# A change to a kernel

A Trainium2 kernel in Tile for eight cores. Each change is traced through the code before it is run; then its result is given, and at the end why.

## The inputs

From the reference program:

~~~python
D_MODEL = 1024
BATCH = 1
SEQ = 1024
DEPTH = 1
CHUNK = 64
N_MIXERS = 4
EPS = 1e-6
D_FF = 2816
NEG_INF = -1e30
HGRN_HEADS = 8
HGRN_HEAD_DIM = D_MODEL // HGRN_HEADS
GLA_HEADS = 4
GLA_KEY_DIM = D_MODEL // 2
GLA_VALUE_DIM = D_MODEL
GLA_HEAD_K = GLA_KEY_DIM // GLA_HEADS
GLA_HEAD_V = GLA_VALUE_DIM // GLA_HEADS
GLA_GATE_RANK = 16
GLA_GATE_NORMALIZER = 16.0
ATTN_HEADS = 16
ATTN_HEAD_DIM = D_MODEL // ATTN_HEADS
LEFT_CHUNKS = 8
BAND = (LEFT_CHUNKS + 1) * CHUNK
REL_CLIP = 2 * CHUNK
N_REL = REL_CLIP + CHUNK
LRU_WIDTH = D_MODEL
LRU_HEADS = 4
LRU_BLOCK = LRU_WIDTH // LRU_HEADS
CONV_WIDTH = 4
LRU_C = 8.0
kernel_name = 'hybrid_chunk_causal_encoder'
_drawn_inputs = setup_float32
def setup_float32(seed: int = 0) -> dict:
    key = jax.random.key(0)
    keys = iter(jax.random.split(key, 32))
    def normal(shape, scale):
        return scale * jax.random.normal(next(keys), shape, jnp.float32)
    n_a, n_b, n_c, n_d = [len(range(m, DEPTH, N_MIXERS)) for m in range(N_MIXERS)]
    d = D_MODEL
    a0 = jax.random.uniform(next(keys), (n_d, LRU_WIDTH), jnp.float32, minval=0.9, maxval=0.999)
    return {
        'x': normal((BATCH, SEQ, d), 1.0),
        'ffn_w_gate_up': normal((DEPTH, 2, d, 2 * D_FF), d ** -0.5),
        'ffn_w_down': normal((DEPTH, 2, D_FF, d), D_FF ** -0.5),
        'norm_gains': 1.0 + normal((DEPTH, 3, d), 0.02),
        'final_norm_gain': 1.0 + normal((d,), 0.02),
        'hgrn_w_in': normal((n_a, d, 4 * d), d ** -0.5),
        'hgrn_lower_bound_logits': normal((DEPTH + 1, d), 0.5),
        'hgrn_norm_gain': 1.0 + normal((n_a, HGRN_HEAD_DIM), 0.02),
        'hgrn_w_out': normal((n_a, d, d), d ** -0.5),
        'gla_w_in': normal((n_b, d, 2 * GLA_KEY_DIM + 2 * GLA_VALUE_DIM), d ** -0.5),
        'gla_w_gate_down': normal((n_b, d, GLA_GATE_RANK), d ** -0.5),
        'gla_w_gate_up': normal((n_b, GLA_GATE_RANK, GLA_KEY_DIM), GLA_GATE_RANK ** -0.5),
        'gla_gate_bias': normal((n_b, GLA_KEY_DIM), 0.1),
        'gla_norm_gain': 1.0 + normal((n_b, GLA_HEAD_V), 0.02),
        'gla_w_out': normal((n_b, GLA_VALUE_DIM, d), GLA_VALUE_DIM ** -0.5),
        'attn_w_qkv': normal((n_c, d, 3 * d), d ** -0.5),
        'attn_rel_bias': normal((n_c, ATTN_HEADS, N_REL), 0.1),
        'attn_w_out': normal((n_c, d, d), d ** -0.5),
        'lru_w_in': normal((n_d, d, 2 * LRU_WIDTH), d ** -0.5),
        'lru_conv_w': normal((n_d, CONV_WIDTH, LRU_WIDTH), CONV_WIDTH ** -0.5),
        'lru_conv_b': normal((n_d, LRU_WIDTH), 0.02),
        'lru_w_a': normal((n_d, LRU_HEADS, LRU_BLOCK, LRU_BLOCK), LRU_BLOCK ** -0.5),
        'lru_b_a': normal((n_d, LRU_WIDTH), 0.02),
        'lru_w_x': normal((n_d, LRU_HEADS, LRU_BLOCK, LRU_BLOCK), LRU_BLOCK ** -0.5),
        'lru_b_x': normal((n_d, LRU_WIDTH), 0.02),
        'lru_lambda': jnp.log(a0) - jnp.log1p(-a0),
        'lru_w_out': normal((n_d, LRU_WIDTH, d), LRU_WIDTH ** -0.5),
    }
def setup_float32(seed=0):
    import zlib
    import numpy as np
    out = dict(_drawn_inputs(seed))
    spreads = {}
    factors = {'norm_gains': 3.004, 'final_norm_gain': 2.703, 'hgrn_norm_gain': 5.301}
    for name, (base, spread) in spreads.items():
        noise = np.random.default_rng([zlib.crc32(name.encode()), seed]).standard_normal(out[name].shape)
        drawn = base * np.exp(spread * noise) if base else spread * noise
        out[name] = __import__('jax').numpy.asarray(drawn.astype(out[name].dtype))
    for name, factor in factors.items():
        out[name] = (out[name] * factor).astype(out[name].dtype)
    return out
def setup_inputs():
    return {k: jnp.asarray(v).astype(jnp.bfloat16) for k, v in setup_float32(0).items()}
~~~

## The kernel

This version passes the check below.

~~~python
import numpy as np
import concourse.bass as bass
from concourse import mybir
BF = mybir.dt.bfloat16
F32 = mybir.dt.float32
I32 = mybir.dt.int32
U8 = mybir.dt.uint8
ALU = mybir.AluOpType
ACT = mybir.ActivationFunctionType
D = 1024
DFF = 2816
TS = [256, 256, 256, 256]
BASE = [sum(TS[:i]) for i in range(len(TS))]
TM = max(TS)
NB = len(TS)
OFF = [b // 8 for b in BASE]
EPS = 1e-6
QH = DFF // 4
MAGIC = 0x5F3759DF
MXB = 1024 // TM
TB = TM // 8
PK = 128 // TB
NCM = TM // 128
def input_shard_spec():
    return {}
def _tables():
    s = np.arange(32)[:, None]
    t = np.arange(32)[None, :]
    masks = [(s == t)]
    for lev in range(5):
        h = 1 << lev
        masks.append(((s // h) % 2 == 0) & (t // h == s // h + 1))
    m = np.concatenate([np.tile(x.astype(np.float32), (4, 1)) for x in masks], axis=1)
    p = np.arange(128)
    comb = (p[:, None] % TB == p[None, :] % TB).astype(np.float32)
    return np.concatenate([np.eye(128, dtype=np.float32), m, comb], axis=1)
class Flow:
    def __init__(self):
        self.t, self.tasks, self.ev = 0.0, [], {}
    def add(self, prio, gen):
        self.tasks.append([prio, len(self.tasks), 0.0, None, gen])
    def set(self, name, delay=0.0):
        self.ev[name] = self.t + delay
    def run(self):
        while self.tasks:
            best, soon = None, None
            for k in self.tasks:
                at = k[2]
                if k[3] is not None:
                    if k[3] not in self.ev:
                        continue
                    at = max(at, self.ev[k[3]])
                if at <= self.t + 1e-9:
                    if best is None or (k[0], k[1]) < (best[0], best[1]):
                        best = k
                elif soon is None or at < soon:
                    soon = at
            if best is None:
                assert soon is not None, [k[3] for k in self.tasks]
                self.t = soon
                continue
            try:
                w = next(best[4])
                if isinstance(w, str):
                    best[3] = w
                else:
                    best[3], best[2] = None, self.t + (w or 0.0)
            except StopIteration:
                self.tasks.remove(best)
def kernel(tc, ins, outs):
    nc = tc.nc
    G = [list(range(8))]
    x = ins["x"][0]
    wgu = ins["ffn_w_gate_up"][0]
    wdn = ins["ffn_w_down"][0]
    gains = ins["norm_gains"][0]
    w_in = ins["hgrn_w_in"][0]
    w_out = ins["hgrn_w_out"][0]
    lbl = ins["hgrn_lower_bound_logits"]
    hng = ins["hgrn_norm_gain"]
    fng = ins["final_norm_gain"]
    out = outs[0][0]
    tab = nc.inline_tensor(_tables(), name="tab")
    pid = nc.partition_id([mybir.EngineType.SP, mybir.EngineType.Activation])
    qi = pid % 4
    gi = pid // 4
    sp = nc.sync
    fl = Flow()
    def mm(o, lhsT, rhs, start, stop, **kw):
        nc.tensor.matmul(o, lhsT=lhsT, rhs=rhs, start=start, stop=stop, **kw)
        fl.t += max(int(np.prod(rhs.shape[1:])), 48) / 1950.0
    def tr(o, i, idn):
        nc.tensor.transpose(o, i, idn)
        fl.t += 0.066
    with (
        tc.sbuf_pool(name="const", bufs=1) as cp,
        tc.sbuf_pool(name="w", bufs=1) as wp,
        tc.sbuf_pool(name="act8", bufs=2) as a8,
        tc.sbuf_pool(name="mid", bufs=2) as md,
        tc.sbuf_pool(name="mx", bufs=MXB) as mx,
        tc.psum_pool(name="pmm", bufs=3) as pmm,
        tc.psum_pool(name="pacc", bufs=1) as pacc,
        tc.psum_pool(name="pmix", bufs=2) as pmix,
        tc.psum_pool(name="ptp", bufs=2) as ptp,
    ):
        def newton(r, ss, shape):
            newton_(r, ss, shape, 1.0 / D, EPS)
        def newton_(r, ss, shape, mul, add):
            p, n = shape
            t = md.tile([128, n], F32, name=f"nt{n}")
            y = md.tile([128, n], F32, name=f"ny{n}")
            a = md.tile([128, n], F32, name=f"na{n}")
            t, y, a = t[0:p, :], y[0:p, :], a[0:p, :]
            nc.vector.tensor_scalar(t, ss, mul, add, ALU.mult, ALU.add)
            nc.vector.tensor_scalar(a.bitcast(I32), t.bitcast(I32), 1, None, ALU.arith_shift_right)
            nc.vector.tensor_scalar(y.bitcast(I32), a.bitcast(I32), -1.0, float(MAGIC), ALU.mult, ALU.add)
            for c, dst in ((-3.0, y), (-12.0, r)):
                if n == 1:
                    nc.vector.scalar_tensor_tensor(a, y, t, y, ALU.mult, ALU.mult)
                else:
                    nc.vector.tensor_tensor(a, y, y, ALU.mult)
                    nc.vector.tensor_tensor(a, a, t, ALU.mult)
                nc.vector.scalar_tensor_tensor(dst, a, c, y, ALU.add, ALU.mult)
        xs = [wp.tile([128, 2048], BF, name=f"xs{i}", tag=f"xs{i}") for i in range(2)]
        xtile = {}
        n = 0
        for b in range(NB):
            v = x[BASE[b]:BASE[b] + TS[b], :].rearrange("(t g) d -> t g d", g=2)
            for i in range(TS[b] // 256):
                xtile[b, i] = (xs[n // 2][:, n % 2 * D:n % 2 * D + D], v[i * 128:(i + 1) * 128, bass.ds(gi, 1), :])
                n += 1
        def load_x(b, i, q):
            dst, src = xtile[b, i]
            q.dma_start(out=dst, in_=src[:, 0, :])
        wf = {}
        for f in range(2):
            wa = wp.tile([128, 8, 512], BF, name=f"wa{f}")
            wb = wp.tile([128, 8, 896], BF, name=f"wb{f}")
            wd = wp.tile([128, 6, D], BF, name=f"wd{f}")
            wf[f] = (wa, wb, wd)
        def ffn_loads(f):
            wa, wb, wd = wf[f]
            def cols(dst, lo, n, hf):
                return dst, wgu[f].rearrange("(k p) n -> p k n", p=128)[:, :, bass.ds(qi * QH + (hf * DFF + lo), n)]
            gu = [cols(wa[:, :, hf * 256:hf * 256 + 256], 0, 256, hf) for hf in range(2)]
            gu += [cols(wb[:, :, hf * 384:hf * 384 + 384], 256, 384, hf) for hf in range(2)]
            gu += [cols(wb[:, :, 768 + hf * 64:832 + hf * 64], 640, 64, hf) for hf in range(2)]
            dn = [(wd[:, 2 * i:2 * i + n, :], wdn[f][bass.ds(qi * QH + i * 256, n * 128), :].rearrange("(c p) n -> p c n", p=128))
                  for i, n in ((0, 2), (1, 2), (2, 1))]
            dn.append((wd[64:128, 5, :], wdn[f][bass.ds(qi * QH + 640, 64), :]))
            return gu, dn
        def wcol(f, c, hf):
            wa, wb, _ = wf[f]
            if c < 2:
                return wa[:, :, hf * 256 + c * 128:hf * 256 + c * 128 + 128]
            if c < 5:
                return wb[:, :, hf * 384 + (c - 2) * 128:hf * 384 + (c - 1) * 128]
            return wb[:, :, 768:896]
        xk = list(xtile)
        load_x(*xk[0], sp)
        load_x(*xk[1], nc.scalar)
        gp = nc.gpsimd
        tabf = cp.tile([128, 128 + 192 + 128], F32, name="tabf")
        gp.dma_start(tabf[:], tab[:])
        rows = cp.tile([32, 128], BF, name="rows")
        nc.vector.memset(rows[:], 0.0)
        gp.dma_start(rows[0:24, :], gains.rearrange("a (k p) -> (a k) p", p=128))
        rows2 = cp.tile([2, 128], BF, name="rows2")
        hg = cp.tile([128, 128], BF, name="hg")
        gp.dma_start(hg[:], hng[:, :].to_broadcast([128, 128]))
        gf = cp.tile([128, D // PK], BF, name="gf")
        for q in range(PK):
            gp.dma_start(gf[q * TB:(q + 1) * TB, :], fng[q * (D // PK):(q + 1) * (D // PK)].unsqueeze(0).to_broadcast([TB, D // PK]))
        gp.tensor_scalar(gf[:], gf[:], 1.0 / 16.0, None, ALU.mult)
        gu0, dn0 = ffn_loads(0)
        for dst, src in gu0[0:4]:
            sp.dma_start(out=dst, in_=src)
        for dst, src in gu0[4:6] + dn0:
            sp.dma_start(out=dst, in_=src)
        for k in xk[2:]:
            load_x(*k, sp)
        sp.dma_start(out=rows2[:], in_=lbl[:, bass.ds(pid * 128, 128)])
        xown = cp.tile([128, D], BF, name="xown")
        for b in range(NB):
            n = TS[b] // 8
            sp.dma_start(out=xown[OFF[b]:OFF[b] + n, :], in_=x[bass.ds(pid * n + BASE[b], n), :])
        win_t = wp.tile([128, 4096], BF, name="win", tag="win")
        win = win_t[:].rearrange("p (k n) -> p k n", k=8)
        for j in range(4):
            sp.dma_start(out=win[:, :, j * 128:(j + 1) * 128],
                         in_=w_in.rearrange("(k p) n -> p k n", p=128)[:, :, bass.ds(pid * 128 + j * D, 128)])
        wo = []
        chain = []
        def wload(dst, src):
            i = sp.dma_start(out=dst, in_=src)
            if len(chain) >= 3:
                tc.add_manual_dep(i.ins, chain[-3].ins.name, mybir.DependencyInfo(mybir.DependencyClass.Sync, mybir.DependencyReason.DATA))
            chain.append(i)
        for hf in range(2):
            t = wp.tile([128, 4096], BF, name=f"wo{hf}", tag=f"wo{hf}")
            v = t[:].rearrange("p (h n) -> p h n", h=8)
            for q in range(2):
                wload(v[:, 4 * q:4 * q + 4, :], w_out.rearrange("(h p) n -> p h n", p=128)[:, 4 * q:4 * q + 4, hf * 512:(hf + 1) * 512])
            wo.append(v)
        for dst, src in sum(ffn_loads(1), []):
            wload(dst, src)
        ident = cp.tile([128, 128], BF, name="ident")
        nc.vector.tensor_copy(ident[:], tabf[:, 0:128])
        half = cp.tile([128, 128], BF, name="half")
        nc.vector.tensor_scalar(half[:], tabf[:, 0:128], 0.5, None, ALU.mult)
        ones = cp.tile([128, 128], BF, name="ones")
        nc.vector.memset(ones[:], 1.0)
        mdiag = cp.tile([128, 32], F32, name="mdiag")
        gp.tensor_copy(mdiag[:], tabf[:, 128:160])
        mlev = cp.tile([128, 5, 4, 32], U8, name="mlev")
        for c in range(4):
            gp.tensor_copy(mlev[:, :, c, :], tabf[:, 160:320].rearrange("p (l t) -> p l t", l=5))
        hgs = cp.tile([128, 128], F32, name="hgs")
        gt = cp.tile([128, 32], F32, name="gt")
        lbt = cp.tile([128, 8], F32, name="lbt")
        fa, fb, na, nb1 = (lbt[:, i:i + 1] for i in (2, 3, 4, 5))
        amat = []
        for b in range(MXB):
            a = cp.tile([128, NCM, 128], BF, name=f"amat{b}")
            gp.memset(a[:], 0.0)
            amat.append(a)
        xTo = cp.tile([128, 8, 128], BF, name="xTo")
        def consts0():
            rp = ptp.tile([128, 32], BF, name="rp", tag="tp")
            tr(rp[:], rows[:], ident[0:32, 0:32])
            nc.vector.tensor_scalar(gt[:, 0:24], rp[:, 0:24], 1.0 / 16.0, None, ALU.mult)
            yield 0
        def consts():
            yield "gu00"
            rp = ptp.tile([128, 2], BF, name="rp2", tag="tp")
            tr(rp[:], rows2[:], ident[0:2, 0:2])
            nc.vector.tensor_copy(gt[:, 24:26], rp[:])
            nc.vector.tensor_tensor(lbt[:, 0:1], gt[:, 24:25], gt[:, 25:26], ALU.subtract)
            nc.scalar.activation(lbt[:, 1:2], lbt[:, 0:1], ACT.Tanh, scale=0.5)
            nc.vector.tensor_scalar(lbt[:, 2:3], lbt[:, 1:2], -0.25, 0.25, ALU.mult, ALU.add)
            nc.vector.tensor_scalar(lbt[:, 3:4], lbt[:, 1:2], 0.25, 0.75, ALU.mult, ALU.add)
            nc.vector.tensor_scalar(lbt[:, 4:5], lbt[:, 1:2], 0.25, -0.25, ALU.mult, ALU.add)
            nc.vector.tensor_scalar(lbt[:, 5:6], lbt[:, 1:2], -0.25, 0.25, ALU.mult, ALU.add)
            nc.vector.tensor_scalar(hgs[:], hg[:], float(np.sqrt(128.0) / 16.0), None, ALU.mult)
            tp = ptp.tile([128, 8, 128], BF, name="tpo", tag="tp")
            for k in range(8):
                tr(tp[:, k, :], xown[:, k * 128:(k + 1) * 128], ident[:])
            nc.scalar.copy(xTo[:], tp[:])
        hT_of, recv_of = {}, {}
        def xprep(b):
            th = TS[b] // 2
            if b:
                yield f"hT{b - 1}"
                yield 0.011 * TS[b - 1]
            hp = a8.tile([128, 4 * TM], BF, name="hT", tag="hT")
            hT = hp[:, 0:8 * th].rearrange("p (k t) -> p k t", k=8)
            hT_of[0, b] = lambda k: hT[:, k, :]
            for i in range(th // 128):
                t = xtile[b, i][0]
                st = md.tile([128, 2], F32, name="st", bufs=4)
                sq = md.tile([128, D], BF, name="sq", bufs=1)
                nc.scalar.activation(sq[:], t, ACT.Square, accum_out=st[:, 0:1])
                newton(st[:, 1:2], st[:, 0:1], (128, 1))
                xn = md.tile([128, D], BF, name="xn")
                nc.vector.tensor_scalar(xn[:], t, st[:, 1:2], None, ALU.mult)
                yield 4.0 if b == 0 else 2.0
                tp = ptp.tile([128, 8, 128], BF, name="tpx", tag="tp")
                for k in range(8):
                    tr(tp[:, k, :], xn[:, k * 128:(k + 1) * 128], ident[:])
                dst = hT[:, :, i * 128:(i + 1) * 128]
                nc.vector.tensor_tensor(dst[:, 0:5, :], tp[:, 0:5, :], gt[:, 0:5].unsqueeze(2).to_broadcast([128, 5, 128]), ALU.mult)
                for k in range(5, 8):
                    nc.scalar.activation(dst[:, k, :], tp[:, k, :], ACT.Copy, scale=gt[:, k:k + 1])
            fl.set(f"hT{b}", 0.5)
        def ffn(f, b):
            th = TS[b] // 2
            yield f"hT{b}" if f == 0 else f"h2{b}"
            hT = hT_of[f, b]
            wd = wf[f][2]
            hid = md.tile([128, 6, TM // 2], BF, name="hid", bufs=2)
            for c in range(6):
                p = pmm.tile([128, 2, 256], F32, name="pgu", tag="mm")
                for hf in range(2 if c < 5 else 1):
                    for k in range(8):
                        mm(p[:, hf, 0:th], wcol(f, c, hf)[:, k, :], hT(k), k == 0, k == 7)
                sg = md.tile([128, 256], BF, name="sg")
                if c < 5:
                    nc.scalar.activation(sg[:, 0:th], p[:, 0, 0:th], ACT.Silu)
                    nc.vector.tensor_tensor(hid[:, c, 0:th], sg[:, 0:th], p[:, 1, 0:th], ALU.mult)
                else:
                    nc.scalar.activation(sg[64:128, 0:th], p[0:64, 0, 0:th], ACT.Silu)
                    nc.vector.tensor_tensor(hid[64:128, c, 0:th], sg[64:128, 0:th], p[64:128, 0, 0:th], ALU.mult)
                yield 0
            fl.set(f"gu{f}{b}")
            part_t = a8.tile([128, 4 * TM], BF, name="part", tag="part")
            part = part_t[:, 0:8 * th].rearrange("p (s d t) -> p s d t", s=8, d=8)
            nd = 512 // th
            for d2 in range(8 // nd):
                pd = pmm.tile([128, nd, th], F32, name="pd", tag="mm")
                for c in range(6):
                    lo = 0 if c < 5 else 64
                    for d1 in range(nd):
                        dc = d2 * nd + d1
                        mm(pd[:, d1, :], wd[lo:128, c, dc * 128:(dc + 1) * 128], hid[lo:128, c, 0:th], c == 0 and d1 == 0, c == 5 and d1 == nd - 1)
                    if c == 2:
                        yield 0
                dst = part[:, :, d2 * nd:(d2 + 1) * nd, :].rearrange("p s d t -> p d s t")
                src = pd[:].rearrange("p d (s t) -> p d s t", s=8)
                if d2 % 2:
                    nc.scalar.copy(dst, src)
                else:
                    nc.vector.tensor_copy(dst, src)
                if d2 < 8 // nd - 1:
                    yield 0
            recv = a8.tile([128, 4 * TM], BF, name="recv", tag="recv")
            rv = recv[:, 0:8 * th].rearrange("p (r n) -> p r n", r=8)
            with tc.collective(replica_groups=G, shared_outs=[rv], sems=1) as cc:
                inc = cc.remote_dma_broadcast_einops(rv, part.rearrange("p s d t -> p s (d t)"), remote_sem=cc.sems[0],
                                                     rearrange="R p S n -> S p R n")
                cc.wait_inc(cc.sems[0], inc, acquire=[rv])
            recv_of[f, b] = rv
            fl.set(f"recv{f}{b}", 3.8 if TS[b] == 512 else 3.2)
        def reduce_parts(f, b, first):
            tb = TS[b] // 8
            rv = recv_of[f, b].rearrange("p (g r) (d t) -> p g r d t", g=2, d=8)
            acc_t = pacc.tile([128, 512], F32, name="acc", tag="acc")
            acc = acc_t[:, 0:8 * tb].rearrange("p (d t g) -> p d g t", d=8, g=2)
            if first is not None:
                mm(acc, ident[:], first.rearrange("p d (t g) -> p d g t", g=2), True, False)
            for r in range(4):
                mm(acc, (half if f == 0 else ident)[:], rv[:, :, r, :, :].rearrange("p g d t -> p d g t"), first is None and r == 0, r == 3)
            return acc_t[:, 0:8 * tb].rearrange("p (d t) -> p d t", d=8)
        x2T = cp.tile([128, 8, 128], F32, name="x2T")
        hag_of, ro_of = {}, {}
        def normT(src, tb, gidx, dst, split=False):
            sq = md.tile([128, 512], BF, name="sqT")
            sqv = sq[:, 0:8 * tb].rearrange("p (k t) -> p k t", k=8)
            xg = md.tile([128, 512], F32, name="xg", bufs=1)
            xgv = xg[:, 0:8 * tb].rearrange("p (k t) -> p k t", k=8)
            with tc.high_priority():
                nc.scalar.activation(sqv, src, ACT.Square)
                nc.vector.tensor_tensor(xgv, src, gt[:, gidx * 8:gidx * 8 + 8].unsqueeze(2).to_broadcast([128, 8, tb]), ALU.mult)
            yield 1.0
            ss = ptp.tile([128, tb], F32, name="ss", tag="tp")
            with tc.high_priority():
                for k in range(8):
                    mm(ss[:], ones[:], sqv[:, k, :], k == 0, k == 7)
                r = md.tile([128, tb], F32, name=f"nr{tb}")
                newton(r[:], ss[:], (128, tb))
                if split:
                    for g in range(2):
                        nc.vector.tensor_tensor(dst[:, 4 * g, :, :], xgv.rearrange("p d (t g) -> p d t g", g=2)[:, :, :, g],
                                                r[:].rearrange("p (t g) -> p t g", g=2)[:, :, g].unsqueeze(1).to_broadcast([128, 8, tb // 2]),
                                                ALU.mult)
                        cp3 = nc.scalar.copy if g else nc.vector.tensor_copy
                        cp3(dst[:, 4 * g + 1:4 * g + 4, :, :].rearrange("p s d t -> p s (d t)"),
                            dst[:, 4 * g, :, :].rearrange("p d t -> p (d t)").unsqueeze(1).to_broadcast([128, 3, 4 * tb]))
                else:
                    nc.vector.tensor_tensor(dst, xgv, r[:].unsqueeze(1).to_broadcast([128, 8, tb]), ALU.mult)
        def reduce1(b):
            yield f"recv0{b}"
            tb = TS[b] // 8
            c0 = OFF[b]
            a = reduce_parts(0, b, xTo[:, :, c0:c0 + tb])
            ho = md.tile([128, 512], BF, name="ho")
            hv = ho[:, 0:8 * tb].rearrange("p (d t) -> p d t", d=8)
            for w in normT(a, tb, 1, hv):
                yield w
            nc.scalar.copy(x2T[:, :, c0:c0 + tb], a)
            hag = a8.tile([128, 8 * TM], BF, name="hag", tag="hag", bufs=2)
            hgv = hag[:, 0:64 * tb].rearrange("p (d r t) -> p d r t", d=8, r=8)
            with tc.collective(replica_groups=G, shared_outs=[hgv], sems=1) as cc:
                inc = cc.remote_dma_broadcast_einops(hgv, hv, remote_sem=cc.sems[0], repeat="R p d t -> S p d R t")
                cc.wait_inc(cc.sems[0], inc, acquire=[hgv])
            hag_of[b] = hag[:, 0:64 * tb].rearrange("p (d t) -> p d t", d=8)
            fl.set(f"hag{b}", 6.5 if tb == 64 else 5.0)
        pj = {}
        def proj(b):
            yield f"hag{b}"
            T = TS[b]
            NC = T // 128
            hag = hag_of[b]
            ps = {}
            for nm, j in (("f", 1), ("q", 0)):
                p = pmm.tile([128, 512], F32, name=f"p{nm}", tag="mm")
                for k in range(8):
                    mm(p[:, 0:T], win[:, k, j * 128:(j + 1) * 128], hag[:, k, :], k == 0, k == 7)
                    if k == 3:
                        yield 0
                ps[nm] = p[:, 0:T]
                if nm == "f":
                    th = mx.tile([128, TM], F32, name="th")[:, 0:T]
                    nc.scalar.activation(th, ps["f"], ACT.Tanh, scale=0.5)
                    kk = mx.tile([128, TM], BF, name="kk")[:, 0:T]
                    nc.vector.tensor_scalar(kk, th, na, nb1, ALU.mult, ALU.add)
                    kG = mx.tile([128, TM], BF, name="kG")[:, 0:T]
                    nc.scalar.activation(kG, th, ACT.Identity, scale=na, bias=nb1)
                    nc.vector.tensor_scalar(th, th, fa, fb, ALU.mult, ALU.add)
                    fg = th
                yield 0
            qs = mx.tile([128, TM], BF, name="qs")[:, 0:T]
            nc.scalar.activation(qs, ps["q"], ACT.Silu)
            qF = mx.tile([128, TM], BF, name="qF")[:, 0:T]
            nc.vector.tensor_tensor(qF, qs, fg, ALU.mult)
            v = mx.tile([128, NCM, 128], BF, name="v")
            gg = mx.tile([128, NCM, 128], BF, name="gg")
            pj[b] = [fg, kk, kG, qs, qF, v, gg]
            fl.set(f"kq{b}", 1.2)
            for c2 in range(NC // 2):
                p = pmm.tile([128, 2, 256], F32, name="pvg", tag="mm")
                for c1 in range(2):
                    c = c2 * 2 + c1
                    for k in range(8):
                        mm(p[:, c1, :], hag[:, k, c * 128:(c + 1) * 128], win[:, k, 256:512], k == 0, k == 7)
                    yield 0
                nc.scalar.copy(v[:, 2 * c2:2 * c2 + 2, :], p[:, :, 0:128])
                sl = mx.tile([128, 2, 128], F32, name="sl")
                nc.scalar.activation(sl[:], p[:, :, 128:256], ACT.Silu)
                gp.tensor_tensor(gg[:, 2 * c2:2 * c2 + 2, :], sl[:], hgs[:].unsqueeze(1).to_broadcast([128, 2, 128]), ALU.mult)
            fl.set(f"vg{b}", 1.0)
        state = {"S": None}
        def mixer(b):
            T = TS[b]
            NC = T // 128
            yield f"kq{b}"
            fg, kk, kG, qs, qF, v, gg = pj[b]
            am_t = mx.tile([128, NCM, 32], BF, name="am")
            am = am_t[:, 0:NC, :]
            A = amat[b % MXB]
            def blocks32(dst, kt, qt):
                for c in range(NC):
                    for j in range(4):
                        o = c * 128 + j * 32
                        nc.tensor.matmul(dst[32 * j:32 * j + 32, c, :], lhsT=kt[:, o:o + 32], rhs=qt[:, o:o + 32], start=True, stop=True,
                                         tile_position=(0, 32 * j))
                        fl.t += 0.025
            p = pmix.tile([128, 4, 32], F32, name="psc", tag="mix")
            blocks32(p, kk, qs)
            nc.vector.tensor_tensor(am, p[:, 0:NC, :], mdiag[:].unsqueeze(1).to_broadcast([128, NC, 32]), ALU.mult)
            P = fg
            dl = 1.1 if T == 512 else 0.8
            for lev in range(7):
                h = 1 << lev
                nb = T // (2 * h)
                if lev < 5:
                    p = pmix.tile([128, 4, 32], F32, name="psc", tag="mix")
                    blocks32(p, kG, qF)
                elif lev == 5:
                    p = pmix.tile([128, 4, 32], F32, name="ps5", tag="mix")
                    for c in range(NC):
                        for m in range(2):
                            o = c * 128 + 64 * m
                            nc.tensor.matmul(p[64 * m:64 * m + 32, c, :], lhsT=kG[:, o:o + 32], rhs=qF[:, o + 32:o + 64], start=True,
                                             stop=True, tile_position=(0, 64 * m))
                            fl.t += 0.025
                else:
                    p = pmix.tile([128, 4, 64], F32, name="ps6", tag="mix")
                    for c in range(NC):
                        o = c * 128
                        nc.tensor.matmul(p[0:64, c, :], lhsT=kG[:, o:o + 64], rhs=qF[:, o + 64:o + 128], start=True, stop=True,
                                         tile_position=(0, 0))
                        fl.t += 0.033
                P2 = P.rearrange("p (n two) -> p n two", two=2)
                q4 = qF.rearrange("p (n two h) -> p n two h", two=2, h=h)
                k4 = kG.rearrange("p (n two h) -> p n two h", two=2, h=h)
                nc.vector.tensor_tensor(q4[:, :, 1, :], q4[:, :, 1, :], P2[:, :, 0:1].to_broadcast([128, nb, h]), ALU.mult)
                nc.vector.tensor_tensor(k4[:, :, 0, :], k4[:, :, 0, :], P2[:, :, 1:2].to_broadcast([128, nb, h]), ALU.mult)
                Pn = mx.tile([128, TM // (2 * h)], F32, name=f"P{lev}")[:, 0:nb]
                nc.vector.tensor_tensor(Pn, P2[:, :, 0], P2[:, :, 1], ALU.mult)
                P = Pn
                if lev < 5:
                    nc.vector.copy_predicated(am, mlev[:, lev, 0:NC, :], p[:, 0:NC, :])
                    if lev == 4:
                        for j in range(4):
                            nc.scalar.copy(A[32 * j:32 * j + 32, 0:NC, 32 * j:32 * j + 32], am[32 * j:32 * j + 32, :, :])
                elif lev == 5:
                    for m in range(2):
                        nc.scalar.copy(A[64 * m:64 * m + 32, 0:NC, 64 * m + 32:64 * m + 64], p[64 * m:64 * m + 32, 0:NC, :])
                else:
                    nc.scalar.copy(A[0:64, 0:NC, 64:128], p[0:64, 0:NC, :])
                yield dl
            yield f"vg{b}"
            tk = ptp.tile([128, 4, 128], BF, name="tk", tag="tp")
            for c in range(NC):
                tr(tk[:, c, :], kG[:, c * 128:(c + 1) * 128], ident[:])
            kT = mx.tile([128, NCM, 128], BF, name="kT")
            nc.scalar.copy(kT[:, 0:NC, :], tk[:, 0:NC, :])
            po = pmm.tile([128, 4, 128], F32, name="po", tag="mm")
            So = state["S"]
            U = pmix.tile([128, 4, 128], F32, name="U", tag="mix")
            yield 0.6
            for c in range(NC):
                mm(U[:, c, :], kT[:, c, :], v[:, c, :], True, True)
            for c in range(NC):
                So = state["S"]
                mm(po[:, c, :], A[:, c, :], v[:, c, :], True, So is None)
                if So is not None:
                    Sb = mx.tile([128, 128], BF, name="Sb", bufs=4)
                    nc.vector.tensor_copy(Sb[:], So[:])
                    mm(po[:, c, :], qF[:, c * 128:(c + 1) * 128], Sb[:], False, True)
                if not (b == NB - 1 and c == NC - 1):
                    Sn = mx.tile([128, 128], F32, name="Sn", bufs=4)
                    if So is None:
                        nc.vector.tensor_copy(Sn[:], U[:, c, :])
                    else:
                        nc.vector.scalar_tensor_tensor(Sn[:], So[:], P[:, c:c + 1], U[:, c, :], ALU.mult, ALU.add)
                    state["S"] = Sn
                yield 0.3
            fl.set(f"state{b}")
            osq = mx.tile([128, 128], BF, name="osq")
            oss = mx.tile([128, 8], F32, name="oss")
            for c in range(NC):
                nc.scalar.activation(osq[:], po[:, c, :], ACT.Square, accum_out=oss[:, c:c + 1])
            newton_(oss[:, 4:4 + NC], oss[:, 0:NC], (128, NC), 1.0, 128.0 * 128.0 * EPS)
            og = mx.tile([128, NCM, 128], BF, name="og")
            for c in range(NC):
                nc.vector.scalar_tensor_tensor(og[:, c, :], po[:, c, :], oss[:, 4 + c:5 + c], gg[:, c, :], ALU.mult, ALU.mult)
            yield 3.0
            to = ptp.tile([128, 512], BF, name="to", tag="tp")
            for c in range(NC):
                tr(to[:, c * 128:(c + 1) * 128], og[:, c, :], ident[:])
            oT = mx.tile([128, TM], BF, name="oT")
            nc.scalar.copy(oT[:, 0:T], to[:, 0:T])
            ro = mx.tile([128, TM], BF, name="ro")[:, 0:T].rearrange("p (r t) -> p r t", r=8)
            with tc.collective(replica_groups=G, shared_outs=[ro], sems=1) as cc:
                inc = cc.remote_dma_broadcast_einops(ro, oT[:, 0:T].rearrange("p (s t) -> p s t", s=8), remote_sem=cc.sems[0],
                                                     rearrange="R p S n -> S p R n")
                cc.wait_inc(cc.sems[0], inc, acquire=[ro])
            ro_of[b] = ro
            fl.set(f"ro{b}", 4.5)
        def outproj(b):
            yield f"ro{b}"
            tb = TS[b] // 8
            acc_t = pacc.tile([128, 512], F32, name="acc", tag="acc")
            acc = acc_t[:, 0:8 * tb].rearrange("p (d t) -> p d t", d=8)
            for dc in range(8):
                for r in range(8):
                    mm(acc[:, dc, :], wo[dc // 4][:, r, (dc % 4) * 128:(dc % 4) * 128 + 128], ro_of[b][:, r, :], r == 0, r == 7)
                yield 0
            x2 = x2T[:, :, OFF[b]:OFF[b] + tb]
            nc.vector.tensor_tensor(x2, acc, x2, ALU.add)
            yield 0.8
            hd = md.tile([128, 8, 8, TB // 2], BF, name="hd", bufs=1)[:, :, :, 0:tb // 2]
            for w in normT(x2, tb, 2, hd, split=True):
                yield w
            h2 = a8.tile([128, 4 * TM], BF, name="h2", tag="h2")
            hv = h2[:, 0:32 * tb].rearrange("p (r n) -> p r n", r=8)
            with tc.collective(replica_groups=G, shared_outs=[hv], sems=1) as cc:
                inc = cc.remote_dma_broadcast_einops(hv, hd.rearrange("p s d t -> p s (d t)"), remote_sem=cc.sems[0],
                                                     rearrange="R p S n -> S p R n")
                cc.wait_inc(cc.sems[0], inc, acquire=[hv])
            hw = hv.rearrange("p r (d t) -> p r d t", d=8)
            hT_of[1, b] = lambda k: hw[:, :, k, :]
            fl.set(f"h2{b}", 6.8)
        def final(b):
            yield f"recv1{b}"
            tb = TS[b] // 8
            pk = 128 // tb
            kp = 8 // pk
            a = reduce_parts(1, b, None)
            z = md.tile([128, 8, TB], BF, name="z", bufs=1)[:, :, 0:tb]
            nc.vector.scalar_tensor_tensor(z, a, 0.5, x2T[:, :, OFF[b]:OFF[b] + tb], ALU.mult, ALU.add)
            yield 0.6
            tp = ptp.tile([128, 512], BF, name="tpz", tag="tp")
            for k in range(8):
                m = k // kp * tb
                nc.tensor.transpose(tp[m:m + tb, (k % kp) * 128:(k % kp) * 128 + 128], z[:, k, :], ident[:], tile_position=(0, m))
                fl.t += 0.066
            fs = md.tile([128, 2], F32, name="fs")
            zs = md.tile([128, 512], BF, name="sqT")
            nc.scalar.activation(zs[:, 0:kp * 128], tp[:, 0:kp * 128], ACT.Square, accum_out=fs[:, 0:1])
            yield 0.6
            ss = ptp.tile([128, 1], F32, name="ssz", tag="tp")
            mm(ss[:], tabf[:, 320:448], fs[:, 0:1], True, True)
            newton(fs[:, 1:2], ss[:], (128, 1))
            y = md.tile([128, 512], BF, name="y", bufs=1)
            nc.vector.scalar_tensor_tensor(y[:, 0:kp * 128], tp[:, 0:kp * 128], fs[:, 1:2], gf[:], ALU.mult, ALU.mult)
            yall = a8.tile([128, 8, TB * 8], BF, name="yall", tag="yall", bufs=2)
            with tc.collective(replica_groups=G, shared_outs=[yall[:]], sems=1) as cc:
                inc = cc.remote_dma_broadcast_einops(yall[:], y[:, 0:kp * 128], remote_sem=cc.sems[0], repeat="R p n -> S p R n")
                cc.wait_inc(cc.sems[0], inc, acquire=[yall[:]])
            for q in range(pk):
                (sp if q % 2 == 0 else gp).dma_start(
                    out=out[BASE[b]:BASE[b] + TS[b], q * kp * 128:(q + 1) * kp * 128].rearrange("(r t) d -> t r d", t=tb),
                    in_=yall[q * tb:(q + 1) * tb, :, :])
        with tc.manual_schedule(engines={mybir.EngineType.PE}):
            for b in range(NB):
                fl.add(0 if b == 0 else 1, xprep(b))
                fl.add(4, ffn(0, b))
                fl.add(2, reduce1(b))
                fl.add(3.5, proj(b))
                fl.add(3, mixer(b))
                fl.add(3.2, outproj(b))
                fl.add(5, ffn(1, b))
                fl.add(3.3, final(b))
            fl.add(1, consts())
            fl.add(0, consts0())
            fl.run()
~~~

## The check

Each version is built for the chip and then run in the instruction-level simulator with its race detector on. The run must end, and the outputs must be finite and agree with the reference within bounds. A version can fail by a data race, a semaphore race, a deadlock, NaN or inf, wrong values, a read of memory that it has not written, or a refusal by the build. The simulator fills memory that was never written with NaN and refuses most reads of bytes that still belong to an earlier tile. Tile gives a tile its slot at its first write; tiles of one tag take their slots in the order in which the code first writes them, while other ready work may be reordered; a deadlock over slots is found when the kernel is built. The race detector takes semaphore waits and drains, with what follows from them, as order. Queue order serves between TensorE's matmuls and transposes, except in the row-tile case below; on another engine it does not order a compute instruction's write after an earlier compute instruction's read, whatever the distance. It also counts as data races, when nothing orders them, two engines on one PSUM bank and 32-partition quadrant, reads included; two matmuls from different row tiles of one tiling mode into one bank and quadrant; and two Pool instructions in which different Q7 cores both read or both write the same 16 partitions, the cores being counted from each operand's start partition. A wait on an engine's compute instruction covers its earlier compute instructions. Most reads of SBUF or PSUM bytes last written under another tensor's name are refused, padding included.

## Change 1, to the kernel above

~~~diff
--- before.py
+++ after.py
@@ -17,6 +17,7 @@
 EPS = 1e-6
 QH = DFF // 4
 MAGIC = 0x5F3759DF
+RS = -0.3125
 MXB = 1024 // TM
 TB = TM // 8
 PK = 128 // TB
@@ -86,8 +87,9 @@
     gi = pid // 4
     sp = nc.sync
     fl = Flow()
+    gate_mm = [None]
     def mm(o, lhsT, rhs, start, stop, **kw):
-        nc.tensor.matmul(o, lhsT=lhsT, rhs=rhs, start=start, stop=stop, **kw)
+        gate_mm[0] = nc.tensor.matmul(o, lhsT=lhsT, rhs=rhs, start=start, stop=stop, **kw)
         fl.t += max(int(np.prod(rhs.shape[1:])), 48) / 1950.0
     def tr(o, i, idn):
         nc.tensor.transpose(o, i, idn)
@@ -103,24 +105,25 @@
         tc.psum_pool(name="pmix", bufs=2) as pmix,
         tc.psum_pool(name="ptp", bufs=2) as ptp,
     ):
-        def newton(r, ss, shape):
-            newton_(r, ss, shape, 1.0 / D, EPS)
-        def newton_(r, ss, shape, mul, add):
+        def rsqrt(r, t, shape, add=None):
             p, n = shape
-            t = md.tile([128, n], F32, name=f"nt{n}")
-            y = md.tile([128, n], F32, name=f"ny{n}")
-            a = md.tile([128, n], F32, name=f"na{n}")
-            t, y, a = t[0:p, :], y[0:p, :], a[0:p, :]
-            nc.vector.tensor_scalar(t, ss, mul, add, ALU.mult, ALU.add)
+            y = md.tile([128, n], F32, name=f"ny{n}")[0:p, :]
+            a = md.tile([128, n], F32, name=f"na{n}")[0:p, :]
+            if add is not None:
+                u = md.tile([128, n], F32, name=f"nt{n}")[0:p, :]
+                nc.vector.tensor_scalar(u, t, add, None, ALU.add)
+                t = u
             nc.vector.tensor_scalar(a.bitcast(I32), t.bitcast(I32), 1, None, ALU.arith_shift_right)
             nc.vector.tensor_scalar(y.bitcast(I32), a.bitcast(I32), -1.0, float(MAGIC), ALU.mult, ALU.add)
-            for c, dst in ((-3.0, y), (-12.0, r)):
-                if n == 1:
-                    nc.vector.scalar_tensor_tensor(a, y, t, y, ALU.mult, ALU.mult)
-                else:
-                    nc.vector.tensor_tensor(a, y, y, ALU.mult)
-                    nc.vector.tensor_tensor(a, a, t, ALU.mult)
-                nc.vector.scalar_tensor_tensor(dst, a, c, y, ALU.add, ALU.mult)
+            if n == 1:
+                nc.vector.scalar_tensor_tensor(a, y, t, y, ALU.mult, ALU.mult)
+            else:
+                nc.vector.tensor_tensor(a, y, y, ALU.mult)
+                nc.vector.tensor_tensor(a, a, t, ALU.mult)
+            w = md.tile([128, n], F32, name=f"nw{n}")[0:p, :]
+            nc.vector.scalar_tensor_tensor(w, a, -4.2, a, ALU.add, ALU.mult)
+            nc.vector.scalar_tensor_tensor(w, w, 7.0, a, ALU.add, ALU.mult)
+            nc.vector.scalar_tensor_tensor(r, w, -7.0, y, ALU.add, ALU.mult)
         xs = [wp.tile([128, 2048], BF, name=f"xs{i}", tag=f"xs{i}") for i in range(2)]
         xtile = {}
         n = 0
@@ -158,20 +161,21 @@
             return wb[:, :, 768:896]
         xk = list(xtile)
         load_x(*xk[0], sp)
-        load_x(*xk[1], nc.scalar)
         gp = nc.gpsimd
         tabf = cp.tile([128, 128 + 192 + 128], F32, name="tabf")
-        gp.dma_start(tabf[:], tab[:])
+        nc.scalar.dma_start(out=tabf[:, 0:128], in_=tab[:, 0:128])
+        gp.dma_start(tabf[:, 128:448], tab[:, 128:448])
         rows = cp.tile([32, 128], BF, name="rows")
         nc.vector.memset(rows[:], 0.0)
-        gp.dma_start(rows[0:24, :], gains.rearrange("a (k p) -> (a k) p", p=128))
+        nc.scalar.dma_start(out=rows[0:24, :], in_=gains.rearrange("a (k p) -> (a k) p", p=128))
         rows2 = cp.tile([2, 128], BF, name="rows2")
         hg = cp.tile([128, 128], BF, name="hg")
         gp.dma_start(hg[:], hng[:, :].to_broadcast([128, 128]))
         gf = cp.tile([128, D // PK], BF, name="gf")
         for q in range(PK):
             gp.dma_start(gf[q * TB:(q + 1) * TB, :], fng[q * (D // PK):(q + 1) * (D // PK)].unsqueeze(0).to_broadcast([TB, D // PK]))
-        gp.tensor_scalar(gf[:], gf[:], 1.0 / 16.0, None, ALU.mult)
+        gff = cp.tile([128, D // PK], F32, name="gff")
+        load_x(*xk[1], nc.scalar)
         gu0, dn0 = ffn_loads(0)
         for dst, src in gu0[0:4]:
             sp.dma_start(out=dst, in_=src)
@@ -190,26 +194,37 @@
             sp.dma_start(out=win[:, :, j * 128:(j + 1) * 128],
                          in_=w_in.rearrange("(k p) n -> p k n", p=128)[:, :, bass.ds(pid * 128 + j * D, 128)])
         wo = []
-        chain = []
-        def wload(dst, src):
-            i = sp.dma_start(out=dst, in_=src)
-            if len(chain) >= 3:
-                tc.add_manual_dep(i.ins, chain[-3].ins.name, mybir.DependencyInfo(mybir.DependencyClass.Sync, mybir.DependencyReason.DATA))
-            chain.append(i)
         for hf in range(2):
             t = wp.tile([128, 4096], BF, name=f"wo{hf}", tag=f"wo{hf}")
-            v = t[:].rearrange("p (h n) -> p h n", h=8)
-            for q in range(2):
-                wload(v[:, 4 * q:4 * q + 4, :], w_out.rearrange("(h p) n -> p h n", p=128)[:, 4 * q:4 * q + 4, hf * 512:(hf + 1) * 512])
-            wo.append(v)
-        for dst, src in sum(ffn_loads(1), []):
-            wload(dst, src)
+            wo.append(t[:].rearrange("p (h n) -> p h n", h=8))
+        SYNC = mybir.DependencyInfo(mybir.DependencyClass.Sync, mybir.DependencyReason.DATA)
+        gate = {}
+        def late_loads():
+            yield "gate"
+            chain = [gate["ins"], gate["ins"]]
+            jobs = []
+            for hf in range(2):
+                for q in range(2):
+                    jobs.append((wo[hf][:, 4 * q:4 * q + 4, :],
+                                 w_out.rearrange("(h p) n -> p h n", p=128)[:, 4 * q:4 * q + 4, hf * 512:(hf + 1) * 512]))
+            gu1, dn1 = ffn_loads(1)
+            for dst, src in gu1[0:4]:
+                jobs += [(dst[:, 4 * q:4 * q + 4, :], src[:, 4 * q:4 * q + 4, :]) for q in range(2)]
+            jobs += gu1[4:] + dn1
+            for dst, src in jobs:
+                i = sp.dma_start(out=dst, in_=src)
+                tc.add_manual_dep(i.ins, chain[-2].ins.name, SYNC)
+                chain.append(i)
         ident = cp.tile([128, 128], BF, name="ident")
         nc.vector.tensor_copy(ident[:], tabf[:, 0:128])
         half = cp.tile([128, 128], BF, name="half")
         nc.vector.tensor_scalar(half[:], tabf[:, 0:128], 0.5, None, ALU.mult)
         ones = cp.tile([128, 128], BF, name="ones")
         nc.vector.memset(ones[:], 1.0)
+        onesf = cp.tile([1, 128], F32, name="onesf")
+        nc.vector.memset(onesf[:], 1.0)
+        epsr = cp.tile([1, TB], F32, name="epsr")
+        nc.vector.memset(epsr[:], D * EPS)
         mdiag = cp.tile([128, 32], F32, name="mdiag")
         gp.tensor_copy(mdiag[:], tabf[:, 128:160])
         mlev = cp.tile([128, 5, 4, 32], U8, name="mlev")
@@ -224,11 +239,12 @@
             a = cp.tile([128, NCM, 128], BF, name=f"amat{b}")
             gp.memset(a[:], 0.0)
             amat.append(a)
+        gp.tensor_scalar(gff[:], gf[:], float(np.sqrt(D) * RS), None, ALU.mult)
         xTo = cp.tile([128, 8, 128], BF, name="xTo")
         def consts0():
             rp = ptp.tile([128, 32], BF, name="rp", tag="tp")
             tr(rp[:], rows[:], ident[0:32, 0:32])
-            nc.vector.tensor_scalar(gt[:, 0:24], rp[:, 0:24], 1.0 / 16.0, None, ALU.mult)
+            nc.vector.tensor_scalar(gt[:, 0:24], rp[:, 0:24], float(np.sqrt(D) * RS), None, ALU.mult)
             yield 0
         def consts():
             yield "gu00"
@@ -241,7 +257,7 @@
             nc.vector.tensor_scalar(lbt[:, 3:4], lbt[:, 1:2], 0.25, 0.75, ALU.mult, ALU.add)
             nc.vector.tensor_scalar(lbt[:, 4:5], lbt[:, 1:2], 0.25, -0.25, ALU.mult, ALU.add)
             nc.vector.tensor_scalar(lbt[:, 5:6], lbt[:, 1:2], -0.25, 0.25, ALU.mult, ALU.add)
-            nc.vector.tensor_scalar(hgs[:], hg[:], float(np.sqrt(128.0) / 16.0), None, ALU.mult)
+            gp.tensor_scalar(hgs[:], hg[:], float(np.sqrt(128.0) * RS), None, ALU.mult)
             tp = ptp.tile([128, 8, 128], BF, name="tpo", tag="tp")
             for k in range(8):
                 tr(tp[:, k, :], xown[:, k * 128:(k + 1) * 128], ident[:])
@@ -260,7 +276,7 @@
                 st = md.tile([128, 2], F32, name="st", bufs=4)
                 sq = md.tile([128, D], BF, name="sq", bufs=1)
                 nc.scalar.activation(sq[:], t, ACT.Square, accum_out=st[:, 0:1])
-                newton(st[:, 1:2], st[:, 0:1], (128, 1))
+                rsqrt(st[:, 1:2], st[:, 0:1], (128, 1), D * EPS)
                 xn = md.tile([128, D], BF, name="xn")
                 nc.vector.tensor_scalar(xn[:], t, st[:, 1:2], None, ALU.mult)
                 yield 4.0 if b == 0 else 2.0
@@ -344,9 +360,10 @@
             ss = ptp.tile([128, tb], F32, name="ss", tag="tp")
             with tc.high_priority():
                 for k in range(8):
-                    mm(ss[:], ones[:], sqv[:, k, :], k == 0, k == 7)
+                    mm(ss[:], ones[:], sqv[:, k, :], k == 0, False)
+                mm(ss[:], onesf[0:1, :], epsr[0:1, 0:tb], False, True)
                 r = md.tile([128, tb], F32, name=f"nr{tb}")
-                newton(r[:], ss[:], (128, tb))
+                rsqrt(r[:], ss[:], (128, tb))
                 if split:
                     for g in range(2):
                         nc.vector.tensor_tensor(dst[:, 4 * g, :, :], xgv.rearrange("p d (t g) -> p d t g", g=2)[:, :, :, g],
@@ -362,6 +379,9 @@
             tb = TS[b] // 8
             c0 = OFF[b]
             a = reduce_parts(0, b, xTo[:, :, c0:c0 + tb])
+            if b == 0:
+                gate["ins"] = gate_mm[0]
+                fl.set("gate")
             ho = md.tile([128, 512], BF, name="ho")
             hv = ho[:, 0:8 * tb].rearrange("p (d t) -> p d t", d=8)
             for w in normT(a, tb, 1, hv):
@@ -373,7 +393,7 @@
                 inc = cc.remote_dma_broadcast_einops(hgv, hv, remote_sem=cc.sems[0], repeat="R p d t -> S p d R t")
                 cc.wait_inc(cc.sems[0], inc, acquire=[hgv])
             hag_of[b] = hag[:, 0:64 * tb].rearrange("p (d t) -> p d t", d=8)
-            fl.set(f"hag{b}", 6.5 if tb == 64 else 5.0)
+            fl.set(f"hag{b}", 7.0 if tb == 64 else 6.0)
         pj = {}
         def proj(b):
             yield f"hag{b}"
@@ -511,7 +531,7 @@
             oss = mx.tile([128, 8], F32, name="oss")
             for c in range(NC):
                 nc.scalar.activation(osq[:], po[:, c, :], ACT.Square, accum_out=oss[:, c:c + 1])
-            newton_(oss[:, 4:4 + NC], oss[:, 0:NC], (128, NC), 1.0, 128.0 * 128.0 * EPS)
+            rsqrt(oss[:, 4:4 + NC], oss[:, 0:NC], (128, NC), 128.0 * 128.0 * EPS)
             og = mx.tile([128, NCM, 128], BF, name="og")
             for c in range(NC):
                 nc.vector.scalar_tensor_tensor(og[:, c, :], po[:, c, :], oss[:, 4 + c:5 + c], gg[:, c, :], ALU.mult, ALU.mult)
@@ -527,7 +547,7 @@
                                                      rearrange="R p S n -> S p R n")
                 cc.wait_inc(cc.sems[0], inc, acquire=[ro])
             ro_of[b] = ro
-            fl.set(f"ro{b}", 4.5)
+            fl.set(f"ro{b}", 4.2)
         def outproj(b):
             yield f"ro{b}"
             tb = TS[b] // 8
@@ -551,7 +571,7 @@
                 cc.wait_inc(cc.sems[0], inc, acquire=[hv])
             hw = hv.rearrange("p r (d t) -> p r d t", d=8)
             hT_of[1, b] = lambda k: hw[:, :, k, :]
-            fl.set(f"h2{b}", 6.8)
+            fl.set(f"h2{b}", 6.4)
         def final(b):
             yield f"recv1{b}"
             tb = TS[b] // 8
@@ -572,9 +592,9 @@
             yield 0.6
             ss = ptp.tile([128, 1], F32, name="ssz", tag="tp")
             mm(ss[:], tabf[:, 320:448], fs[:, 0:1], True, True)
-            newton(fs[:, 1:2], ss[:], (128, 1))
+            rsqrt(fs[:, 1:2], ss[:], (128, 1), D * EPS)
             y = md.tile([128, 512], BF, name="y", bufs=1)
-            nc.vector.scalar_tensor_tensor(y[:, 0:kp * 128], tp[:, 0:kp * 128], fs[:, 1:2], gf[:], ALU.mult, ALU.mult)
+            nc.vector.scalar_tensor_tensor(y[:, 0:kp * 128], tp[:, 0:kp * 128], fs[:, 1:2], gff[:], ALU.mult, ALU.mult)
             yall = a8.tile([128, 8, TB * 8], BF, name="yall", tag="yall", bufs=2)
             with tc.collective(replica_groups=G, shared_outs=[yall[:]], sems=1) as cc:
                 inc = cc.remote_dma_broadcast_einops(yall[:], y[:, 0:kp * 128], remote_sem=cc.sems[0], repeat="R p n -> S p R n")
@@ -595,4 +615,5 @@
                 fl.add(3.3, final(b))
             fl.add(1, consts())
             fl.add(0, consts0())
+            fl.add(0, late_loads())
             fl.run()
~~~

### Trace

1. The hunks in order.
   - `RS`, and `gate_mm` recorded by `mm`.
   - `newton` becomes `rsqrt`, a cubic with a new `nw{n}` tile.
   - The load of the table's first 128 columns and the `rows` load move to the scalar queue; `xk[1]` follows them. A new `gff` replaces the scaled `gf`.
   - The wo and FFN-1 loads move into `late_loads`, gated on a matmul.
   - `onesf` and `epsr` are added. The gains are scaled by sqrt(D)·RS. `hgs` moves to Pool.
   - `normT` adds one K=1 fp32 matmul.
   - The delays change: hag 5.0→6.0, ro 4.5→4.2, h2 6.8→6.4 (TB = 32 in every block).
   - `final` reads `gff`. `late_loads` is added at priority 0.

2. Does the cubic give the right scale? `w=(a-4.2)*a`, `w=(w+7)*a`, `r=(w-7)*y`. At a=1 this is 1−4.2+7−7 = −3.2, and −3.2·−0.3125 = 1. The polynomial is the third-order series of 1/sqrt(a), so a seed error near 3.5% leaves about 1e-5. The argument is now the sum, not the mean: sqrt(D) in `gt` and `gff` restores it, and `D * EPS` matches. `hgs` keeps sqrt(128). Values hold.

3. Operands. Without `add`, `t` is PSUM `ss`. `tensor_tensor(a, a, t)` has one PSUM input, within the VectorE limit the Trainium skill states on its PSUM page. `onesf[0:1,:]` and `epsr[0:1,0:tb]` are both fp32 and are memset before any read. The matmul continues the `ss` group with start False, so it adds. Every matmul and transpose that enters that bank, small row tile or full height, has its stationary operand start at partition 0, so two row tiles of one mode do not meet. `gff` is [128,256], matching `y[:, 0:256]`.

4. Space in bytes per partition.
   - wp: 8192+69632+8192+16384 = 102400.
   - act8: 4096+4096+4096+8192+4096+8192 = 32768.
   - const: 15520 + 1024 + 512 + 128 = 17184.
   - mid: 21568 + 384 − 256 = 21696.
   - mx: 9408·4 = 37632.
   - The sum is 211680 against about 208 KiB. It fits as far as the printed tiles go.

5. Late loads. `gate["ins"]` is the last matmul of `reduce_parts` for block 0. The first two jobs depend on it, and each later one depends on the job two before. wo and FFN-1 weights are first read in `outproj` and `ffn(1,b)`, both traced later. The gate matmul needs none of these weights, so no cycle arises here.

6. PE order is fixed by `Flow` under `manual_schedule`, so the changed delays change PE order. Which PSUM tile is held half-written across a yield? `outproj` writes `acc` (`pacc`, bufs=1, tag "acc") and does `yield 0` after each `dc`. `reduce1` writes the same tag and has priority 2 against 3.2. Can a `recv0{b}` event fall inside an `outproj`? The clock must be run.

7. Costs: an FFN column chunk is 1.050, c5 0.525, a half down pass 0.788; a proj half group 0.525; reduce 0.656; ss 0.2215; a mixer level 0.2; an outproj `dc` 0.197.
   - xprep(0) ends at 4.528, hT0 at 5.028. ffn(0,0) ends 15.077, with xprep(1) and consts inside; recv00 = 18.277.
   - reduce1(0) runs 18.756–19.412; its ss ends at 20.684, so hag0 = 26.684. ffn(0,1) ends 25.938; recv01 = 29.138.
   - ffn(0,2) c0 ends 26.989, then proj(0) runs; kq0 = 30.289. reduce1(1) runs 30.139–30.796; its ss ends 32.468, so hag1 = 38.468.
   - Mixer 0 runs levels between chunks; lev6 ends 38.947. proj(1) runs from there; mixer 0 writes `po` by 42.558, waits 3.0 from 43.609.

8. Continue.
   - ffn(0,2) ends 46.572; recv02 = 49.772. ffn(0,3) c0 ends 47.622; mixer 0 ends 47.754; ro0 = 47.754+4.2 = 51.954.
   - reduce1(2) runs 50.254–50.911, before ro0. Its ss ends 52.383; hag2 = 58.383. outproj(0) runs 52.483–54.124 with no recv event inside, so that trip is clean. Its ss ends 57.103; h20 = 63.503.

9. The last ffn(0) block.
   - ffn(0,3): c4 55.174, c5 55.831, half passes 56.619, 57.891, 58.810. At 58.810 proj(2) is ready (priority 3.5 against 4) and delays the final half pass.
   - Mixer 1 finishes c=1 at 58.022 and waits 3.0 from 58.810; its transposes end 62.093, so ro1 = 66.293.
   - proj(2) ends 63.143, mixer 2 opens until 63.543, the last half pass ends 64.331. recv03 = 64.331+3.2 = 67.531.
   - ffn(1,0) c0 ends 65.381, mixer 2 lev1 65.581, c1 66.631, lev2 66.831.
   - outproj(1) starts at 66.831. Its `dc` steps end 67.028, 67.225, 67.422, 67.619. At 67.619 recv03 has passed, and reduce1(3) has the lower number. `fl.run` picks it, with `dc` 4 to 7 of outproj(1) untraced.

10. What does that order do? reduce1(3)'s first `mm(acc, ...)` needs the single "acc" slot, which outproj(1)'s tile holds until its VectorE add into x2 reads it. That add needs `dc` 4–7, which stand behind reduce1(3)'s matmul in the fixed PE order. Each waits for the other: a slot cycle, found at build.

11. Would the old delays show the same? With hag 5.0 and ro 4.5, proj(0) precedes ffn(0,2), mixer 1 finishes sooner, and ro1 lands near 64, with recv03 near 67. outproj(1) is over before recv03, so the old order avoids it. The new margin is about 0.7 after the start of outproj(1) and 0.9 before its end.

12. Remaining places. The `pmm` slots reach three half-written tiles (pd, pvg, po) around 42.4 without a fourth. `hgs` and `gff` on Pool read DMA-written tiles under Tile's tracking.

13. Weighing: numerics, operands and space hold. The one fault is the interleave of reduce1(3) into outproj(1) over the single `acc` slot, which the fixed PE order makes certain if the clock above is right. The forecast is a deadlock over slots at build.

Verdict before the run: it deadlocks (chance of passing: 12 in 100).

### Result

The version deadlocked.

~~~text
concourse.bass_interp.DeadlockException: Deadlock detected!
Tile acc_1860 (needed by I-1861, InstMatmult from kernel.py::92) is waiting for a slot of tag 'acc' (without tag= or offset=, a tile's tag is its name) of pool 'pacc' (bufs=1); all of that tag's slots are held by acc_1827.
If the tiles on a line above must be live at the same time, raise bufs= for their tag or give some of them another tag.
Core 0, ins I-1862, InstMatmult from kernel.py::92 deadlocked waiting for instruction I-1861, InstMatmult from kernel.py::92 to start in instruction I-1862
Core 0, ins I-1863, InstMatmult from kernel.py::92 deadlocked waiting for instruction I-1862, InstMatmult from kernel.py::92 to start in instruction I-1863
Core 0, ins I-1869, InstActivation from kernel.py::357 deadlocked waiting for instruction I-1865, InstMatmult from kernel.py::92 to complete in instruction I-1869
Core 0, ins I-1870, InstTensorTensor from kernel.py::358 deadlocked waiting for instruction I-1865, InstMatmult from kernel.py::92 to complete in instruction I-1870
Core 0, ins I-1870, InstTensorTensor from kernel.py::358 deadlocked waiting for instruction I-1869, InstActivation from kernel.py::357 to complete in instruction I-1870
Core 0, ins I-1872, InstMatmult from kernel.py::454 deadlocked waiting for instruction I-1865, InstMatmult from kernel.py::92 to start in instruction I-1872
Core 0, ins I-1873, InstMatmult from kernel.py::454 deadlocked waiting for instruction I-1872, InstMatmult from kernel.py::454 to start in instruction I-1873
Core 0, ins I-1874, InstMatmult from kernel.py::454 deadlocked waiting for instruction I-1873, InstMatmult from /o
~~~

## Trying a fix

Steps 9 and 10 found it. The message's acc_1827 is outproj(1)'s tile: 32 matmuls, four `dc`, fit before acc_1860, whose I-1861 begins reduce1(3). A repair can keep an outproj sum whole; PSUM's eight banks are taken, and restored delays would only move the overlap.

~~~diff
--- before.py
+++ after.py
@@ -557,5 +557,4 @@
                 for r in range(8):
                     mm(acc[:, dc, :], wo[dc // 4][:, r, (dc % 4) * 128:(dc % 4) * 128 + 128], ro_of[b][:, r, :], r == 0, r == 7)
-                yield 0
             x2 = x2T[:, :, OFF[b]:OFF[b] + tb]
             nc.vector.tensor_tensor(x2, acc, x2, ALU.add)
~~~

All 64 matmuls of an outproj and the add that empties `acc` are now traced before any other task, so no clock value can put a reduction between them. No space changes. The new risk is a shifted PE order: a mixer step may wait up to 1.576 longer, and later `pmm` or `ptp` overlaps move. One ffn, one proj and one mixer hold at most three `pmm` tiles, so a pass is likely. Chance of passing: 82 in 100.

The patched version passed the check.

The pass confirms that keeping each `outproj` sum whole removes the deadlock, on a version not run on a chip. It cures the fault and gives up the interleaving of other TensorE tasks between `dc` trips, for every block. Change 1's new delays stay. Two sentences of the try go too far. That restored delays would only move the overlap was not run, and step 11 estimates that they avoid it; they would leave the pauses in `outproj` open to the next change of the clock. A mixer step can now wait up to 1.576 in all, which is about 1.38 longer than the 0.197 of one `dc`.

## Why change 1 failed

The rule comes from the message and the stated slot behaviour: a tag with one slot passes to a new tile only after the old tile's last use, and here `manual_schedule` fixes the PE order. Before the change `outproj` had the same `yield 0` and the same slot. Only the clock of `Flow` kept every `recv0` event out of those pauses; nothing in the code did.

On a chip. The build stops while the instructions are being ordered, so no program exists and nothing reaches a chip.

The trace in hindsight. Steps 9 and 10 decided it, and they hold: 64.331 + 3.2 = 67.531 falls between the `dc` ends 67.422 and 67.619. The matmul I-1872, after the reduction, likely belongs to level 3 of mixer 2, ready at 66.831 + 0.8 = 67.631.

Recounted and right: step 4's 211680 bytes, step 7's task costs and step 9's times. Step 11's old-delay times (ro1 near 64, `recv03` near 67) are estimates, not run. The deadlock alone said nothing of the numerics; the patched version's pass bears out steps 2 to 4, and step 12's reliance on Tile's tracking, as far as the check tests them.

To carry over. When a change moves delays in a generator scheduler that fixes PE order, replay the clock for every `yield` between matmuls into a `bufs=1` PSUM tag, and check whether a higher-priority task that first-writes that tag can become ready there.
